# Transformer trunk with gated FFNs, HGRN and gMLP mixers, memory cross-attention

A Trainium2 kernel in raw Bass, and a series of changes to it. Each change is traced through the code, then its result is given.

The kernel runs a trunk of feed-forward, HGRN and gMLP phases on `x`, with keys and values for memory cross-attention written to `k_scratch` and `v_scratch` first. Weight blocks stream through four lanes of `raw`; the scalar engine forms `w_hi`, the vector engine the remainder `w_lo`, and the tensor engine runs each unit of matmuls into `acc[j]`, counted by `unit_done`. In the HGRN phase every head takes four steps `j`, in which the vector, scalar and Pool engines share the rows of `tmp` for the gates, decays and products. All ordering between engines comes from counting semaphores such as `acc_read`, `q_sig`, `q_ready` and `khat_ready`, each raised by the producing instruction and waited on with a value computed from the head or block index.

## The inputs

The reference program's inputs, by name, type and shape:

~~~text
x: float32 [1, 512, 1024]
mem: float32 [1, 256, 1024]
mem_norm: float32 [1024]
lb_logits: float32 [3, 1024]
ffn1_norm: float32 [2, 1024]
ffn1_w_in: float32 [2, 1024, 5632]
ffn1_w_out: float32 [2, 2816, 1024]
mix_norm: float32 [2, 1024]
mem_w_kv: float32 [2, 1024, 2048]
hgrn_w_in: float32 [1, 1024, 5120]
hgrn_gnorm: float32 [1, 128]
hgrn_w_out: float32 [1, 2048, 1024]
gmlp_w_in: float32 [1, 1024, 5120]
gmlp_ln_g: float32 [1, 2048]
gmlp_ln_b: float32 [1, 2048]
gmlp_w_s: float32 [1, 8, 128, 128]
gmlp_b_s: float32 [1, 8, 128]
gmlp_w_out: float32 [1, 3072, 1024]
ffn2_norm: float32 [2, 1024]
ffn2_w_in: float32 [2, 1024, 5632]
ffn2_w_out: float32 [2, 2816, 1024]
final_norm: float32 [1024]
~~~

## The kernel

This version passes the check below. Parts that the changes do not touch are left out, as marked.

~~~python
from contextlib import ExitStack
import numpy as np
import concourse.bass as bass
from concourse import mybir
from concourse.alu_op_type import AluOpType as ALU
F32 = mybir.dt.float32
F32R = mybir.dt.float32r
I32 = mybir.dt.int32
ACT = mybir.ActivationFunctionType
AX_X = mybir.AxisListType.X
P = 128
EPS = 1e-6
D = 1024
DB = D // P
T = 512
MEM = 256
MB = MEM // P
FF = 2816
FB = FF // P
HEADS = 8
CHUNK = 64
NCH = T // CHUNK
TB = T // P
GW = 2048
GB = GW // P
GROUPS = 8
XH = 4
XSCALE = 256 ** -0.5
KU = 8
LANES = 4
VECTORS = (("mem_norm", DB), ("ffn1_norm", 2 * DB), ("mix_norm", 2 * DB), ("ffn2_norm", 2 * DB),
           ("final_norm", DB), ("lb_logits", 3 * DB), ("hgrn_gnorm", 1), ("gmlp_ln_g", GB), ("gmlp_ln_b", GB))
ROWS = {}
# ... lines 34 to 37 left out
NROWS = _at
# ... lines 39 to 42 left out
    def __init__(self, units, groups):
        self.q0, self.g0 = Phase.quad, Phase.group
        self.units, self.groups = units, groups
        Phase.quad += units // LANES
        Phase.group += groups
    @property
    def end_quad(self):
        return self.q0 + self.units // LANES
def hybrid_trunk(nc, a, out):
# ... lines 52 to 58 left out
    LAST_QUAD = Phase.quad
    def blocks_of(w):
        return w.rearrange("(kb p) c -> p kb c", p=P)
# ... lines 62 to 66 left out
    OUT_ROWS = {"ffn_out": [(0, 0, 8), (8, 8, 8), (16, 16, FB - 16)],
                "hgrn_out": [(8, 16, 8), (0, 0, 8)],
                "gmlp_out": [(16, 16, 8), (0, 0, 8), (8, 8, 8)]}
    GAINS = [ROWS["ffn1_norm"], ROWS["mix_norm"], ROWS["ffn2_norm"],
             ROWS["ffn1_norm"] + DB, ROWS["mix_norm"] + DB, ROWS["ffn2_norm"] + DB, ROWS["final_norm"]]
    k_scratch = nc.dram_tensor("k_scratch", (32, P, MEM), F32).ap()
    v_scratch = nc.dram_tensor("v_scratch", (32, P, MEM), F32).ap()
    with ExitStack() as ctx:
        def sb(name, shape, dt=F32):
            return ctx.enter_context(nc.sbuf_tensor(name, shape, dt))
        sems = {}
        def sem(name):
            if name not in sems:
                sems[name] = ctx.enter_context(nc.semaphore(name))
            return sems[name]
        x = sb("x", [P, DB, T])
        with nc.sbuf_tensor("raw", [P, LANES, KU, P], F32) as raw:
# ... lines 84 to 96 left out
        with nc.sbuf_tensor("h_hi", [P, DB, T], F32R) as h_hi, nc.sbuf_tensor("h_lo", [P, DB, T], F32R) as h_lo:
# ... lines 98 to 100 left out
        with nc.sbuf_tensor("act_hi", [P, 24, T], F32R) as act_hi, nc.sbuf_tensor("act_lo", [P, 24, T], F32R) as act_lo:
            pass
        work = sb("work", [P, 48, T])
        acc = [ctx.enter_context(nc.psum_tensor(f"acc{i}", [P, T], F32)) for i in range(LANES)]
        mix = [ctx.enter_context(nc.psum_tensor(f"mix{i}", [P, T], F32)) for i in range(4)]
# ... lines 106 to 113 left out
        def f32(ap):
            return ap.bitcast(F32)
# ... lines 116 to 121 left out
        def stand_alone(eng):
            eng.sem_inc(sem("wait_passed"), 1)
        def ahead(q, j):
            return (q, j + 2) if j + 2 < LANES else (q + 1, j - 2)
        def blocks_ahead(kind, r, g):
            rows = OUT_ROWS[kind]
            return rows[(r + (g >= 2)) % len(rows)][2]
# ... lines 129 to 139 left out
            def __init__(self, layer, phase, kv_at, tmp_at):
                self.layer, self.ph = layer, phase
                self.kT = work[:, kv_at:kv_at + 4, :].rearrange("p b (k m) -> p (b k) m", k=2)
                self.v = work[:, kv_at + 4:kv_at + 8, :].rearrange("p b (k mb c) -> p (b k) mb c", k=2, mb=MB)
                self.qT = work[:, tmp_at:tmp_at + 4, :]
                self.p = work[:, tmp_at + 4:tmp_at + 6, :].rearrange("p b (k m) -> p (b k) m", k=2)
                self.pT = work[:, tmp_at + 6:tmp_at + 8, :]
            def load(self, pool):
                pool.wait_ge(unit_done, LANES * self.ph.q0)
                for j in range(LANES):
                    pool.wait_ge(sem(f"k_stored{j}"), 16 * 8)
                    pool.wait_ge(sem(f"kv_stored{j}"), 16 * 8)
                b = 16 * self.layer
                pool.dma_start(self.kT, k_scratch[b:b + DB].rearrange("b p m -> p b m")).then_inc(sem("kv_loaded"), 16)
                pool.dma_start(self.v.rearrange("p b mb c -> p b (mb c)"),
                               v_scratch[b + DB:b + 2 * DB].rearrange("b p m -> p b m")).then_inc(sem("kv_loaded"), 16)
# ... lines 156 to 222 left out
            def scalar(self, act, s):
                if s % 2 == 1 and s >= 5 and (s - 5) // 2 < XH:
                    h = (s - 5) // 2
                    n = XH * self.layer + h
                    act.wait_ge(sem("pv_done"), n + 1)
                    for dv in range(2):
                        act.activation(act_hi[:, 16 + 2 * h + dv, :], mix[2 + dv][:],
                                       ACT.Copy).then_inc(sem("o_mem_hi"), 1)
                if s % 2 == 1 and s >= 3 and (s - 3) // 2 < XH:
                    h = (s - 3) // 2
                    n = XH * self.layer + h
                    act.wait_ge(sem("neg_max_ready"), n + 1)
                    if n:
                        act.wait_ge(sem("p_turned"), n)
                    for tb in range(TB):
                        act.activation(self.p[:, tb, :], mix[tb // 2][:, (tb % 2) * MEM:(tb % 2 + 1) * MEM], ACT.Exp,
                                       bias=small[:, 4 + tb:5 + tb], scale=XSCALE,
                                       accum_out=small[:, 8 + tb:9 + tb]).then_inc(sem("exp_done"), 1)
                if s % 2 == 0 and s >= 4 and (s - 4) // 2 < XH:
                    h = (s - 4) // 2
                    n = XH * self.layer + h
                    act.wait_ge(sem("p_turned"), n + 1)
                    if n:
                        act.wait_ge(sem("pv_done"), n)
                    for mb in range(MB):
                        act.activation(self.pT[:, mb, :], mix[2 + mb][:], ACT.Copy).then_inc(sem("pT_ready"), 1)
        class Hgrn:
            def __init__(self, phase):
                self.ph = phase
                (self.q, self.k, self.b, self.eb, self.enb, self.qdec, self.kinv,
                 self.khat) = (work[:, 8 + i, :] for i in range(8))
                self.vT, self.sg, self.khat_t, self.v_t, self.a_m = (work[:, 32 + i, :] for i in range(5))
                self.state = work[:, 37:39, :].rearrange("p b t -> p (b t)")
                self.mask = pair[:, 0, :].bitcast(I32)
                self.restart = pair[:, 1, :]
                self.decay = small[:, 16:16 + NCH]
                self.lb = small[:, 24:32]
                self.one_less_lb = small[:, 32:40]
            def tensor(self, pe, h, j, finish):
# ... lines 262 to 304 left out
                if j == 3:
                    pe.wait_ge(sem("o_squared"), n + 1)
                    pe.matmul(mix[2][:], ones[:], tmp[:, 4, :], start=True, stop=True).then_inc(sem("oss_done"), 1)
            def unit_of(self, h, j):
                return LANES * (self.ph.q0 + 2 + h) + j
            def vector(self, dve, h, j, own, mixer, finish):
                n = h - 1
                if j == 0:
                    if mixer:
                        dve.wait_ge(sem("khat_ready"), n + 1)
                        dve.wait_ge(unit_done, self.unit_of(h, 0))
                        dve.tensor_tensor(tmp[:, 2, :], acc[3][:], rstd[:], ALU.mult).then_inc(acc_read, 1)
                    if finish:
                        dve.wait_ge(sem("o_rstd"), n)
                        dve.scalar_tensor_tensor(tmp[:, 5, :], mix[1][:], vecs[:, ROWS["hgrn_gnorm"]:ROWS["hgrn_gnorm"] + 1],
                                                 tmp[:, 5, :], ALU.mult, ALU.mult).then_inc(sem("o_scaled"), 1)
                    if own:
                        if mixer:
                            dve.wait_ge(sem("q_ready"), n + 1)
                        dve.wait_ge(unit_done, self.unit_of(h, 1))
                        dve.tensor_tensor(tmp[:, 0, :], acc[0][:], rstd[:], ALU.mult).then_inc(acc_read, 1)
                    if mixer:
                        dve.wait_ge(sem("g_den"), n + 1)
                        dve.reciprocal(tmp[:, 3, :], tmp[:, 3, :]).then_inc(sem("g_sig"), 1)
                        dve.wait_ge(sem("a_done"), n + 1)
                        stand_alone(dve)
                        dve.copy_predicated(self.a_m, self.mask, mix[2][:]).then_inc(sem("a_masked"), 1)
                    if finish:
                        dve.wait_ge(sem("o_hi"), n)
                        dve.tensor_tensor(act_lo[:, h - 2, :], tmp[:, 4, :], f32(act_hi[:, h - 2, :]),
                                          ALU.subtract).then_inc(sem("o_lo"), 1)
                if j == 2:
                    if own:
                        dve.wait_ge(unit_done, self.unit_of(h, 2))
                        if mixer:
                            dve.wait_ge(sem("g_ready"), n + 1)
                        dve.tensor_tensor(tmp[:, 2, :], acc[1][:], rstd[:], ALU.mult).then_inc(acc_read, 1)
                    if mixer:
                        dve.wait_ge(sem("kv_done"), n + 1)
                        for c in range(NCH - 1):
# ... lines 345 to 348 left out
                            else:
                                dve.wait_ge(sem("state_done"), (NCH - 1) * n + c)
                                dve.scalar_tensor_tensor(dst, self.state[:, P * (c - 1):P * c], self.decay[:, c:c + 1],
                                                         kv_c, ALU.mult, ALU.add).then_inc(sem("state_done"), 1)
                    if own:
                        lb, one_less = bass.ds(24 + h, 1), bass.ds(32 + h, 1)
                        dve.wait_ge(sem("f_den"), h + 1)
                        dve.reciprocal(tmp[:, 3, :], tmp[:, 3, :]).then_inc(sem("f_sig"), 1)
                        dve.wait_ge(sem("f_sig"), h + 1)
                        dve.tensor_scalar(tmp[:, 3, :], tmp[:, 3, :], small[:, one_less], small[:, lb], ALU.mult,
                                          ALU.add).then_inc(sem("f_ready"), 1)
                if j == 3 and own:
                    dve.wait_ge(unit_done, self.unit_of(h, 3))
                    dve.tensor_tensor(self.vT, acc[2][:], rstd[:], ALU.mult).then_inc(acc_read, 1)
                    dve.wait_ge(sem("logf_ready"), h + 1)
                    dve.tensor_tensor_scan(self.b, self.restart, tmp[:, 2, :], 0.0, ALU.mult,
                                           ALU.add).then_inc(sem("b_ready"), 1)
                    dve.wait_ge(sem("b_ready"), h + 1)
                    b3 = self.b.rearrange("p (c t) -> p c t", t=CHUNK)
                    dve.tensor_tensor(tmp[:, 2, :].rearrange("p (c t) -> p c t", t=CHUNK),
                                      b3[:, :, CHUNK - 1:CHUNK].to_broadcast([P, NCH, CHUNK]), b3,
                                      ALU.subtract).then_inc(sem("rest_ready"), 1)
                    dve.wait_ge(sem("eb_ready"), h + 1)
                    dve.tensor_copy(self.decay.rearrange("p (c o) -> p c o", o=1),
                                    self.eb.rearrange("p (c t) -> p c t",
                                                      t=CHUNK)[:, :, CHUNK - 1:CHUNK]).then_inc(sem("decay_ready"), 1)
                    dve.wait_ge(sem("q_den"), h + 1)
                    dve.reciprocal(tmp[:, 1, :], tmp[:, 1, :]).then_inc(sem("q_sig"), 1)
            def scalar(self, act, h, j, own, mixer, finish):
                n = h - 1
                g_at = self.ph.g0 + 2 * XH + LANES * h
                if j == 0:
                    if finish:
                        act.wait_ge(sem("oss_done"), n)
                        act.activation(tmp[:, 5, :], mix[2][:], ACT.Ln, bias=small[:, 40:41],
                                       scale=1.0 / P).then_inc(sem("o_log"), 1)
                        act.wait_ge(sem("o_log"), n)
                        act.activation(tmp[:, 5, :], tmp[:, 5, :], ACT.Exp, scale=-0.5).then_inc(sem("o_rstd"), 1)
                    if mixer:
                        act.wait_ge(acc_read, g_at)
                        act.activation(tmp[:, 3, :], tmp[:, 2, :], ACT.Exp, scale=-1.0).then_inc(sem("g_exp"), 1)
                        act.wait_ge(sem("g_exp"), n + 1)
                        act.activation(tmp[:, 3, :], tmp[:, 3, :], ACT.Identity, bias=ones[:, 0:1]).then_inc(sem("g_den"), 1)
                    if own:
                        act.wait_ge(acc_read, g_at + 1)
                        act.activation(tmp[:, 1, :], tmp[:, 0, :], ACT.Exp, scale=-1.0).then_inc(sem("q_exp"), 1)
                        act.wait_ge(sem("q_exp"), h + 1)
                        act.activation(tmp[:, 1, :], tmp[:, 1, :], ACT.Identity, bias=ones[:, 0:1]).then_inc(sem("q_den"), 1)
                    if mixer:
                        act.wait_ge(sem("v_turned"), n + 1)
                        act.activation(self.v_t, mix[3][:], ACT.Copy).then_inc(sem("v_t_ready"), 1)
                        act.wait_ge(sem("khat_turned"), n + 1)
                        act.activation(self.khat_t, mix[0][:], ACT.Copy).then_inc(sem("khat_t_ready"), 1)
                    if finish:
                        act.wait_ge(sem("o_gated"), n)
                        act.activation(act_hi[:, h - 2, :], tmp[:, 4, :], ACT.Copy).then_inc(sem("o_hi"), 1)
                if j == 2 and own:
                    act.wait_ge(acc_read, g_at + 2)
                    act.activation(tmp[:, 3, :], tmp[:, 2, :], ACT.Exp, scale=-1.0).then_inc(sem("f_exp"), 1)
                    act.wait_ge(sem("f_exp"), h + 1)
                    act.activation(tmp[:, 3, :], tmp[:, 3, :], ACT.Identity, bias=ones[:, 0:1]).then_inc(sem("f_den"), 1)
                    act.wait_ge(sem("f_ready"), h + 1)
                    act.activation(tmp[:, 2, :], tmp[:, 3, :], ACT.Ln).then_inc(sem("logf_ready"), 1)
                if j == 3:
                    if mixer:
                        act.wait_ge(sem("o_done"), n + 1)
                        if finish:
                            act.wait_ge(sem("o_lo"), n)
                        act.activation(tmp[:, 4, :], mix[1][:], ACT.Square).then_inc(sem("o_squared"), 1)
                    if own:
                        act.wait_ge(sem("b_ready"), h + 1)
                        act.activation(self.eb, self.b, ACT.Exp).then_inc(sem("eb_ready"), 1)
                        act.activation(self.enb, self.b, ACT.Exp, scale=-1.0).then_inc(sem("enb_ready"), 1)
                        act.wait_ge(sem("rest_ready"), h + 1)
                        act.activation(tmp[:, 2, :], tmp[:, 2, :], ACT.Exp).then_inc(sem("rest_exp"), 1)
            def pool(self, pool, h, j, own, mixer, finish):
                n = h - 1
                if j == 0:
                    if finish:
                        pool.wait_ge(sem("g_ready"), n)
                        pool.wait_ge(sem("o_scaled"), n)
                        pool.tensor_tensor(tmp[:, 4, :], tmp[:, 5, :], self.sg, ALU.mult).then_inc(sem("o_gated"), 1)
                    if mixer:
                        pool.wait_ge(sem("g_sig"), n + 1)
                        if finish:
                            pool.wait_ge(sem("o_gated"), n)
                        pool.tensor_tensor(self.sg, tmp[:, 2, :], tmp[:, 3, :], ALU.mult).then_inc(sem("g_ready"), 1)
                if j == 2 and own:
                    pool.wait_ge(sem("f_ready"), h + 1)
                    stand_alone(pool)
                    pool.tensor_scalar(self.k, tmp[:, 3, :], -1.0, 1.0, ALU.mult, ALU.add).then_inc(sem("k_ready"), 1)
                if j == 3 and own:
                    if mixer:
                        pool.wait_ge(sem("o_done"), n + 1)
                    pool.wait_ge(sem("k_ready"), h + 1)
                    pool.wait_ge(sem("enb_ready"), h + 1)
                    pool.tensor_tensor(self.kinv, self.k, self.enb, ALU.mult).then_inc(sem("qdec_ready"), 1)
                    pool.wait_ge(sem("rest_exp"), h + 1)
                    pool.tensor_tensor(self.khat, self.k, tmp[:, 2, :], ALU.mult).then_inc(sem("khat_ready"), 1)
                    pool.wait_ge(sem("q_sig"), h + 1)
                    pool.tensor_tensor(self.q, tmp[:, 0, :], tmp[:, 1, :], ALU.mult).then_inc(sem("q_ready"), 1)
                    pool.wait_ge(sem("q_ready"), h + 1)
                    pool.tensor_tensor(self.qdec, self.q, self.eb, ALU.mult).then_inc(sem("qdec_ready"), 1)
        class Gmlp:
            def __init__(self, phase):
                self.ph = phase
                self.w_raw = pair[:].rearrange("p b (k s) -> p (b k) s", s=P)
                self.w_turned = pair[:].rearrange("p b (k s) -> p (b k) s", s=P)
                self.row_sums = sq[:].rearrange("p b (k s) -> p (b k) s", s=P)
                self.mean_var = small[:, 48:56].rearrange("p (n z) -> p n z", z=2)
                self.v_rstd = small[:, 56:60]
# ... lines 460 to 601 left out
        def _(sp):
            for mb in range(MB):
                sp.dma_start(mem_raw[:, mb, :], a["mem"][0, mb * P:(mb + 1) * P, :]).then_inc(sem(f"mem_loaded{mb}"), 16)
            def load(q, j, src, nkb=KU, fresh=False):
                if not fresh:
                    sp.wait_ge(unit_done, LANES * q + j - 3)
                    stand_alone(sp)
                sp.dma_start(raw[:, j, 0:nkb, :], src).then_inc(w_loaded[j], 16)
            def cols(block):
                return bass.ds(block * P, P)
            for layer in range(2):
                def kv_body(it, fresh=False):
                    for j in range(LANES):
                        if fresh and j == 3:
                            sp.dma_start(x_raw, a["x"][0].rearrange("(tb p) c -> p tb c", p=P)).then_inc(sem("x_loaded"), 16)
                        load(4 * layer + it, j, kv_w[layer][:, :, cols(LANES * it + j)], fresh=fresh)
                if layer == 0:
                    kv_body(0, fresh=True)
                loop(sp, 1 - layer, 4, kv_body)
            n_ffn = 0
            for kind, ph in phases:
                if kind == "ffn_in":
                    w = ffn_w[n_ffn][0]
                    def body(it):
                        for j in range(LANES):
                            load(ph.q0 + it, j, w[:, :, cols((j % 2) * FB + 2 * it + j // 2)])
                    loop(sp, 0, FB // 2, body)
                elif kind == "hgrn_in":
                    w = hgrn_w[0]
                    def body(it):
                        for j in range(LANES):
                            load(ph.q0 + it, j, w[:, :, cols(4 * DB + LANES * it + j)])
                    loop(sp, 0, 2, body)
                    def body(h):
                        for j in range(LANES):
                            load(ph.q0 + 2 + h, j, w[:, :, cols(DB * j + h)])
                    loop(sp, 0, HEADS, body)
                elif kind == "gmlp_in":
                    w = gmlp_w[0]
                    for first_quad, quads, at in ((0, 2, 2 * GB), (2, 4, GB), (6, 4, 0)):
                        def body(it):
                            for j in range(LANES):
                                load(ph.q0 + first_quad + it, j, w[:, :, cols(at + LANES * it + j)])
                        loop(sp, 0, quads, body)
                else:
                    w = (ffn_w[n_ffn] if kind == "ffn_out" else hgrn_w if kind == "hgrn_out" else gmlp_w)[1]
                    rows = OUT_ROWS[kind]
                    def body(it):
                        for r, (w0, _, nkb) in enumerate(rows):
                            for g in range(LANES):
                                load(ph.q0 + len(rows) * it + r, g, w[:, w0:w0 + nkb, cols(LANES * it + g)], nkb)
                    loop(sp, 0, 2, body)
                    n_ffn += kind == "ffn_out"
            out_v = out[0].rearrange("(tb p) c -> p tb c", p=P)
            for tb in range(TB):
                sp.wait_ge(sem("rows_by_vector" if tb % 2 == 0 else "rows_by_scalar"), tb // 2 + 1)
                sp.dma_start(out_v[:, tb, :], out_rows[:, tb, :]).then_inc(sem("stored"), 16)
            sp.wait_ge(sem("stored"), 16 * TB)
        @block.tensor
        def _(pe):
# ... lines 662 to 669 left out
            pe.wait_ge(sem("gain_loaded"), 16)
            pe.transpose(acc[2][:, 0:DB], vec_rows[0:DB, :], ident[0:DB, 0:DB]).then_inc(sem("vecs_turned"), 1)
            def turn_vectors():
                pe.wait_ge(sem("mem_rstd_wide"), MB)
                for mb in range(MB):
                    pe.matmul(acc[3][:, mb * P:(mb + 1) * P], tmp[:, 5, mb * P:(mb + 1) * P], ident[:], start=True,
                              stop=True)
                pe.wait_ge(sem("rows_loaded"), 16 * (len(VECTORS) - 1))
                pe.transpose(acc[3][:, MEM:MEM + NROWS], vec_rows[0:NROWS, :],
                             ident[0:NROWS, 0:NROWS]).then_inc(sem("vecs_turned"), 1)
            def turn_x(u):
                if u == 0:
                    pe.wait_ge(sem("x_loaded"), 16)
                if u >= 2:
                    pe.wait_ge(sem("x_ready"), u - 1)
                for tb in range(TB):
                    m = pe.transpose(mix[2 + u % 2][:, tb * P:(tb + 1) * P], x_raw[:, tb, u * P:(u + 1) * P], ident[:])
                m.then_inc(sem("x_turned"), 1)
            def unit(q, j, operands, bank, start, stop, each=None):
                pe.wait_ge(w_lo_ready, LANES * q + j + 1)
                last = len(operands) - 1
                for i, (hi, lo) in enumerate(operands):
                    if each:
                        each(i)
                    pe.matmul(bank, w_hi[:, j, i, :], hi, start=(start and i == 0), stop=False)
                    pe.matmul(bank, w_hi[:, j, i, :], lo, start=False, stop=False)
                    m = pe.matmul(bank, w_lo[:, j, i, :], hi, start=False, stop=(stop and i == last))
                m.then_inc(unit_done, 1)
            mem_parts = [(mem_hi[:, k, :], mem_lo[:, k, :]) for k in range(DB)]
            def mem_block(k):
                pe.wait_ge(sem("mem_lo_ready"), k // 2 + 1)
            def kv_turn(q, j, first=False):
                n = LANES * q + j
                pe.wait_ge(acc_read, n + 1)
                if not (first and j < 2):
                    pe.wait_ge(sem("v_staged"), n - 1)
                for mb in range(MB):
                    m = pe.transpose(mix[j % 2][:, mb * P:(mb + 1) * P], tmp[:, j, mb * P:(mb + 1) * P], ident[:])
                m.then_inc(sem("kv_turned"), 1)
            def kv_body(it, first=False):
                for j in range(LANES):
                    if first and j == 2:
                        pe.wait_ge(sem("vecs_ready"), 1)
                    if first and j == 3:
                        pe.wait_ge(sem("vecs_ready"), 2)
                    if not first:
                        pe.wait_ge(acc_read, LANES * it + j - 3)
                    unit(it, j, mem_parts, acc[j][:, 0:MEM], True, True, mem_block if first and j == 0 else None)
                    if first and j == 1:
                        turn_vectors()
                    if j:
                        kv_turn(it, j - 1, first)
                    elif not first:
                        kv_turn(it - 1, 3)
                    if type(it) is int and it < 2:
                        turn_x(LANES * it + j)
# ... lines 726 to 730 left out
            def in_unit(ph, s, it, j, first=False):
                def each(i):
                    pe.wait_ge(h_lo_ready, DB * s + i + 1)
                pe.wait_ge(acc_read, ph.g0 + LANES * it + j - 3)
                unit(ph.q0 + it, j, h_parts, acc[j][:], True, True, each if first and j == 0 else None)
                if first and j == 0:
                    if s == 0:
                        pe.wait_ge(sem("v_staged"), 32)
                    pe.wait_ge(sq_sum_ready, DB * (s + 1))
                    pe.matmul(mix[3][:], ones[:], sq_sum, start=True, stop=True).then_inc(ss_done, 1)
            s = n_ffn = 0
            for i, (kind, ph) in enumerate(phases):
                if kind == "ffn_in":
                    def body(it, first=False):
                        for j in range(LANES):
                            in_unit(ph, s, it, j, first)
# ... lines 747 to 837 left out
        def _(dve):
            def lo(q, j, nkb=KU):
                dve.wait_ge(w_hi_ready, LANES * q + j + 1)
                dve.tensor_tensor(w_lo[:, j, 0:nkb], raw[:, j, 0:nkb], f32(w_hi[:, j, 0:nkb]), ALU.subtract).then_inc(w_lo_ready, 1)
            dve.wait_ge(sem("vecs_turned"), 1)
            dve.tensor_copy(vecs[:, 0:DB], acc[2][:, 0:DB]).then_inc(sem("vecs_ready"), 1)
            dve.wait_ge(sem("vecs_ready"), 1)
            def mem_rest(n):
                pr = slice(2 * n, 2 * n + 2)
                dve.wait_ge(sem("mem_hi_ready"), n + 1)
                dve.tensor_tensor(mem_lo[:, pr, :], mem_g[:, pr, :], f32(mem_hi[:, pr, :]),
                                  ALU.subtract).then_inc(sem("mem_lo_ready"), 1)
            for kb in range(DB):
                dve.wait_ge(sem("mem_turned"), kb // 2 + 1)
                g = ROWS["mem_norm"] + kb
                dve.tensor_scalar(mem_g[:, kb, :], mix[kb // 2][:, (kb % 2) * MEM:(kb % 2 + 1) * MEM], vecs[:, g:g + 1],
                                  None, ALU.mult).then_inc(sem("mem_gained"), 1)
                if kb == 3:
                    lo(0, 0)
                    mem_rest(0)
            for n in range(1, DB // 2):
                mem_rest(n)
            lo(0, 1)
            mss = small[:, 60:62]
            dve.wait_ge(sem("mem_squared"), MB)
            dve.tensor_scalar(mss, mss, 1.0 / D, EPS, ALU.mult, ALU.add).then_inc(sem("mem_var"), 1)
            dve.wait_ge(sem("mem_std"), 1)
            dve.reciprocal(mss, mss).then_inc(sem("mem_rstd"), 1)
            dve.wait_ge(sem("mem_rstd"), 1)
            for mb in range(MB):
                dve.tensor_scalar(tmp[:, 5, mb * P:(mb + 1) * P], ones[:], mss[:, mb:mb + 1], None,
                                  ALU.mult).then_inc(sem("mem_rstd_wide"), 1)
            lo(0, 2)
            dve.wait_ge(sem("vecs_turned"), 2)
            dve.tensor_copy(rstd[:, 0:MEM], acc[3][:, 0:MEM]).then_inc(sem("mem_rstd_ready"), 1)
            dve.tensor_copy(vecs[:], acc[3][:, MEM:MEM + NROWS]).then_inc(sem("vecs_ready"), 1)
            dve.wait_ge(sem("mem_rstd_ready"), 1)
            def take_x(u):
                dve.wait_ge(sem("x_turned"), u + 1)
                dve.tensor_copy(x[:, u, :], mix[2 + u % 2][:]).then_inc(sem("x_ready"), 1)
            def lower_bounds():
# ... lines 879 to 886 left out
                dve.wait_ge(sem("lb_exp"), 1)
                dve.tensor_tensor(top, e[0], e[1], ALU.add).then_inc(sem("lb_step"), 1)
                dve.wait_ge(sem("lb_step"), 3)
                dve.tensor_tensor(top, top, e[2], ALU.add).then_inc(sem("lb_step"), 1)
                dve.wait_ge(sem("lb_step"), 4)
                dve.reciprocal(top, top).then_inc(sem("lb_step"), 1)
                dve.wait_ge(sem("lb_step"), 5)
                dve.tensor_tensor(small[:, 24:32], e[0], top, ALU.mult).then_inc(sem("lb_step"), 1)
                dve.wait_ge(sem("lb_step"), 6)
                dve.tensor_scalar(small[:, 32:40], small[:, 24:32], -1.0, 1.0, ALU.mult, ALU.add).then_inc(sem("lb_step"), 1)
                dve.wait_ge(sem("lb_step"), 7)
            def gained(s, m_, t):
                g = GAINS[s] + m_
                dve.tensor_scalar(t, x[:, m_, :], vecs[:, bass.ds(g, 1)], None, ALU.mult).then_inc(xg_ready, 1)
            def h_rest(s, m_, t):
                dve.wait_ge(h_hi_ready, DB * s + m_ + 1)
                dve.tensor_tensor(h_lo[:, m_, :], t, f32(h_hi[:, m_, :]), ALU.subtract).then_inc(h_lo_ready, 1)
            def kv_body(it, first=False):
                def take(j):
                    dve.wait_ge(unit_done, LANES * it + j + 1)
                    if not first:
                        dve.wait_ge(sem(f"k_stored{j}"), 16 * it)
                        dve.wait_ge(sem("kv_turned"), LANES * it + j - 3)
                    dve.tensor_tensor(tmp[:, j, 0:MEM], acc[j][:, 0:MEM], rstd[:, 0:MEM], ALU.mult).then_inc(acc_read, 1)
                    if type(it) is int and it < 2:
                        take_x(LANES * it + j)
                for j in range(LANES):
                    if first and j == 1:
                        lo(0, 3)
                    if j:
                        take(j - 1)
                    if j == 1:
                        dve.wait_ge(sem("x_ready"), it + 1)
                        gained(0, it, tmp[:, 4, :])
                    if j == 2:
                        h_rest(0, it, tmp[:, 4, :])
                    if not (first and j < 2):
                        lo(*ahead(it, j))
                take(3)
            kv_body(0, first=True)
            kv_body(1)
            lower_bounds()
            loop(dve, 2, 8, kv_body)
            def norm_stats(s):
                dve.wait_ge(ss_done, s + 1)
                dve.tensor_scalar(rstd[:], mix[3][:], 1.0 / D, EPS, ALU.mult, ALU.add).then_inc(var_ready, 1)
                dve.wait_ge(std_ready, s + 1)
                dve.reciprocal(rstd[:], rstd[:]).then_inc(rstd_ready, 1)
                dve.wait_ge(rstd_ready, s + 1)
            s = n_ffn = 0
            for i, (kind, ph) in enumerate(phases):
                if kind == "ffn_in":
# ... lines 939 to 942 left out
                    def body(it, first=False):
                        f0 = FB * n_ffn + 2 * it
                        def gate(j):
                            dve.wait_ge(unit_done, LANES * (ph.q0 + it) + j + 1)
                            dve.tensor_tensor(tmp[:, j, :], acc[j][:], rstd[:], ALU.mult).then_inc(acc_read, 1)
                        def up(j):
                            gate(j)
# ... lines 950 to 1029 left out
                        def take(g):
                            m_, t = LANES * it + g, tmp[:, 4 + g % 2, :]
                            dve.wait_ge(unit_done, LANES * (ph.q0 + nr * it + nr - 1) + g + 1)
                            dve.scalar_tensor_tensor(x[:, m_, :], acc[g][:], scale, x[:, m_, :], ALU.mult,
                                                     ALU.add).then_inc(acc_read, 1)
                            dve.wait_ge(acc_read, ph.g0 + m_ + 1)
                            if final and m_ >= 2:
                                dve.wait_ge(sem("out_turned"), m_ - 1)
                            gained(s, m_, t)
                            if not final:
                                h_rest(s, m_, t)
# ... lines 1041 to 1075 left out
            dve.wait_ge(ss_done, s + 1)
            dve.tensor_scalar(fin, acc[0][:, 0:TB], 1.0 / D, EPS, ALU.mult, ALU.add).then_inc(var_ready, 1)
            dve.wait_ge(std_ready, s + 1)
            dve.reciprocal(fin, fin).then_inc(rstd_ready, 1)
            dve.wait_ge(rstd_ready, s + 1)
            dve.wait_ge(sem("out_staged"), DB)
            for tb in (0, 2):
                dve.tensor_scalar(out_rows[:, tb, :], out_rows[:, tb, :], fin[:, tb:tb + 1], None,
                                  ALU.mult).then_inc(sem("rows_by_vector"), 1)
        @block.scalar
        def _(act):
            act.dma_start(vec_rows[0:DB, :], a["mem_norm"].rearrange("(r c) -> r c", c=P)).then_inc(sem("gain_loaded"), 16)
            act.preload_act_table(ACT.Sqrt)
            def hi(q, j, nkb=KU):
                act.wait_ge(w_loaded[j], 16 * (q + 1))
                act.activation(w_hi[:, j, 0:nkb], raw[:, j, 0:nkb], ACT.Copy).then_inc(w_hi_ready, 1)
            hi(0, 0)
            for n in range(DB // 2):
                pr = slice(2 * n, 2 * n + 2)
                act.wait_ge(sem("mem_gained"), 2 * n + 2)
                act.activation(mem_hi[:, pr, :], mem_g[:, pr, :], ACT.Copy).then_inc(sem("mem_hi_ready"), 1)
            hi(0, 1)
            for mb in range(MB):
                act.wait_ge(sem(f"mem_loaded{mb}"), 16)
                act.activation(mem_junk, mem_raw[:, mb, :], ACT.Square,
                               accum_out=small[:, 60 + mb:61 + mb]).then_inc(sem("mem_squared"), 1)
                act.wait_ge(sem("mem_squared"), mb + 1)
            act.wait_ge(sem("mem_var"), 1)
            act.activation(small[:, 60:62], small[:, 60:62], ACT.Sqrt).then_inc(sem("mem_std"), 1)
            def h_top(s, m_, t):
                act.wait_ge(xg_ready, DB * s + m_ + 1)
                act.activation(h_hi[:, m_, :], t, ACT.Copy).then_inc(h_hi_ready, 1)
            def kv_body(it, first=False):
                def take(q, j, first):
                    act.wait_ge(sem("kv_turned"), LANES * q + j + 1)
                    if not first:
                        act.wait_ge(sem(f"kv_stored{j}"), 16 * q)
                    act.activation(tmp[:, j, MEM:2 * MEM], mix[j % 2][:, 0:MEM], ACT.Copy).then_inc(sem("v_staged"), 1)
                for j in range(LANES):
                    if first and j == 1:
                        hi(0, 3)
                    if j == 1:
                        h_top(0, it, tmp[:, 4, :])
                        if not first:
                            take(it - 1, 3, type(it) is int and it == 1)
                    if j >= 2:
                        take(it, j - 2, first)
                    if not (first and j == 1):
                        hi(*ahead(it, j))
                take(it, 2, first)
            kv_body(0, first=True)
            kv_body(1)
            act.wait_ge(sem("lb_shifted"), 3)
            act.activation(small[:, 72:96], small[:, 72:96], ACT.Exp).then_inc(sem("lb_exp"), 1)
            loop(act, 2, 8, kv_body)
            act.wait_ge(sem("kv_turned"), 32)
            act.wait_ge(sem("kv_stored3"), 16 * 7)
            act.activation(tmp[:, 3, MEM:2 * MEM], mix[1][:, 0:MEM], ACT.Copy).then_inc(sem("v_staged"), 1)
            def root(s):
                act.wait_ge(var_ready, s + 1)
                act.activation(rstd[:], rstd[:], ACT.Sqrt).then_inc(std_ready, 1)
# ... lines 1137 to 1216 left out
                        def take(g):
                            m_, t = LANES * it + g, tmp[:, 4 + g % 2, :]
                            if not final:
                                h_top(s, m_, t)
                            else:
                                act.wait_ge(sem("out_turned"), m_ + 1)
                                act.activation(out_rows[:, :, m_ * P:(m_ + 1) * P],
                                               mix[g][:].rearrange("p (tb c) -> p tb c", tb=TB),
                                               ACT.Copy).then_inc(sem("out_staged"), 1)
# ... lines 1226 to 1265 left out
        def _(pool):
            pool.memset(ident[:], 0.0).then_inc(sem("consts"), 1)
            pool.memset(ones[:], 1.0).then_inc(sem("consts"), 1)
            pool.wait_ge(sem("consts"), 2)
            pool.affine_select(out=ident[:], in_=ident[:], compare_op=ALU.not_equal, fill=1.0, base=0,
                               pattern=[[-1, P]], channel_multiplier=1).then_inc(sem("consts"), 1)
            pool.memset(small[:, 40:41], EPS).then_inc(sem("consts"), 1)
            at = DB
            for name, n in VECTORS[1:]:
                v = a[name]
                flat = v if len(v.shape) == 1 else v.rearrange("l c -> (l c)")
                pool.dma_start(vec_rows[at:at + n, :], flat.rearrange("(r c) -> r c", c=P)).then_inc(sem("rows_loaded"), 16)
                at += n
            mask, restart = pair[:, 0, :].bitcast(I32), pair[:, 1, :]
            pool.memset(mask, 1).then_inc(sem("masks"), 1)
            pool.memset(restart, 1.0).then_inc(sem("masks"), 1)
            pool.memset(sq_sum, 0.0).then_inc(sem("masks"), 1)
            pool.wait_ge(sem("masks"), 3)
            m4 = mask.rearrange("p (n t) -> p n t", n=TB)
# ... lines 1285 to 1288 left out
            pool.affine_select(out=late, in_=late, compare_op=ALU.is_ge, fill=0, base=-CHUNK,
                               pattern=[[0, TB], [0, CHUNK]], channel_multiplier=1).then_inc(sem("masks"), 1)
            pool.memset(restart.rearrange("p (c t) -> p c t", t=CHUNK)[:, :, 0:1], 0.0).then_inc(sem("masks"), 1)
            def squares(s, m_, source, count):
                pool.wait_ge(source, count)
# ... lines 1294 to 1296 left out
                pool.wait_ge(sq_ready, DB * s + m_ + 1)
                pool.tensor_tensor(sq_sum, sq_sum, sq_one, ALU.add).then_inc(sq_sum_ready, 1)
            def store_k(q, j):
                pool.wait_ge(acc_read, LANES * q + j + 1)
                stand_alone(pool)
                pool.dma_start(k_scratch[LANES * q + j], tmp[:, j, 0:MEM]).then_inc(sem(f"k_stored{j}"), 16)
            def store_v(q, j):
                pool.wait_ge(sem("v_staged"), LANES * q + j + 1)
                stand_alone(pool)
                pool.dma_start(v_scratch[LANES * q + j], tmp[:, j, MEM:2 * MEM]).then_inc(sem(f"kv_stored{j}"), 16)
            def kv_body(it, first=False):
                for j in range(LANES):
                    if j == 3:
                        squares(0, it, sem("x_ready"), it + 1)
                    if j == 0:
                        if not first:
                            store_v(it - 1, 3)
                    store_k(it, j)
                    if j:
                        store_v(it, j - 1)
# ... lines 1317 to 1327 left out
                    def body(h, finish=True):
                        for j in range(LANES):
                            hg.pool(pool, h, j, True, True, finish)
# ... lines 1331 to 1357 left out
_INS = ["x", "mem", "mem_norm", "lb_logits", "ffn1_norm", "ffn1_w_in", "ffn1_w_out", "mix_norm", "mem_w_kv",
        "hgrn_w_in", "hgrn_gnorm", "hgrn_w_out", "gmlp_w_in", "gmlp_ln_g", "gmlp_ln_b", "gmlp_w_s", "gmlp_b_s",
        "gmlp_w_out", "ffn2_norm", "ffn2_w_in", "ffn2_w_out", "final_norm"]
_OUTS = [((1, T, D), "float32")]
def kernel(**inputs):
# ... lines 1363 to 1366 left out
    for name in _INS:
        arr = np.ascontiguousarray(inputs[name])
        arrays[f"in_{name}_dram"] = arr
        args[name] = nc.dram_tensor(f"in_{name}_dram", arr.shape, mybir.dt.from_np(arr.dtype),
                                    kind="ExternalInput").ap()
    outs = []
    for i, (shape, dtype) in enumerate(_OUTS):
        dt = mybir.dt.from_np(np.dtype(dtype))
        outs.append(nc.dram_tensor(f"out_{i}_dram", shape, dt, kind="ExternalOutput").ap())
# ... lines 1376 to 1379 left out
~~~

## The check

Each version is built for the chip and then run in the instruction-level simulator with its race detector on. The run must end, and the outputs must be finite and agree with the reference within bounds. A version can fail by a data race (a PSUM bank conflict among them), a semaphore race, a deadlock, NaN or inf, wrong values, a read of memory that it has not written, or a refusal by the build. The simulator fills memory that was never written with NaN and refuses most reads of bytes that still belong to an earlier tile.

## Change 1, to the kernel above

~~~diff
--- before.py
+++ after.py
@@ -433,7 +433,13 @@
                         if finish:
                             pool.wait_ge(sem("o_gated"), n)
                         pool.tensor_tensor(self.sg, tmp[:, 2, :], tmp[:, 3, :], ALU.mult).then_inc(sem("g_ready"), 1)
+                if j == 1 and own:
+                    pool.wait_ge(sem("q_sig"), h + 1)
+                    pool.tensor_tensor(self.q, tmp[:, 0, :], tmp[:, 1, :], ALU.mult).then_inc(sem("q_ready"), 1)
                 if j == 2 and own:
+                    pool.wait_ge(sem("f_exp"), h + 1)
+                    stand_alone(pool)
+                    pool.tensor_scalar(tmp[:, 3, :], tmp[:, 3, :], 1.0, None, ALU.add).then_inc(sem("f_den"), 1)
                     pool.wait_ge(sem("f_ready"), h + 1)
                     stand_alone(pool)
                     pool.tensor_scalar(self.k, tmp[:, 3, :], -1.0, 1.0, ALU.mult, ALU.add).then_inc(sem("k_ready"), 1)
@@ -441,14 +447,13 @@
                     if mixer:
                         pool.wait_ge(sem("o_done"), n + 1)
                     pool.wait_ge(sem("k_ready"), h + 1)
+                    pool.wait_ge(sem("eb_ready"), h + 1)
+                    pool.wait_ge(sem("q_ready"), h + 1)
+                    pool.tensor_tensor(self.qdec, self.q, self.eb, ALU.mult).then_inc(sem("qdec_ready"), 1)
                     pool.wait_ge(sem("enb_ready"), h + 1)
                     pool.tensor_tensor(self.kinv, self.k, self.enb, ALU.mult).then_inc(sem("qdec_ready"), 1)
                     pool.wait_ge(sem("rest_exp"), h + 1)
                     pool.tensor_tensor(self.khat, self.k, tmp[:, 2, :], ALU.mult).then_inc(sem("khat_ready"), 1)
-                    pool.wait_ge(sem("q_sig"), h + 1)
-                    pool.tensor_tensor(self.q, tmp[:, 0, :], tmp[:, 1, :], ALU.mult).then_inc(sem("q_ready"), 1)
-                    pool.wait_ge(sem("q_ready"), h + 1)
-                    pool.tensor_tensor(self.qdec, self.q, self.eb, ALU.mult).then_inc(sem("qdec_ready"), 1)
         class Gmlp:
             def __init__(self, phase):
                 self.ph = phase
~~~

The change makes the Pool engine form `self.q` in its `j == 1` step, form `qdec` before `kinv`, and add 1.0 to `tmp[:, 3, :]` with an `f_den` increment at `j == 2`. Two things are to be checked: whether each head's `tmp[:, 3, :]` gets 1.0 exactly once before its `f_den` reciprocal, and whether `q_sig` can reach `h + 1` while Pool waits at `j == 1`.

At `j == 2` the scalar engine still runs its `ACT.Identity` with `bias=ones[:, 0:1]` on `tmp[:, 3, :]` and raises `f_den`; Pool now adds a second 1.0 and raises it again. Head 0's reciprocal waits for `f_den` at 1, which the scalar engine supplies while Pool is held at `j == 1`. It sees 1.0 once, but each head now counts 2.

`q_sig` is raised at the end of the vector engine's `j == 3`, behind `logf_ready`, `b_ready`, `eb_ready` and `q_den`. In head 0 the vector and scalar engines supply these, so Pool is released, and `f_ready` is already 1.

Pool then issues its add on `tmp[:, 3, :]`. Its next wait, `pool.wait_ge(sem("f_ready"), h + 1)`, was met before that add, and the product into `self.k` reads the same row. The add raises only `f_den`, on which Pool never waits. By the Trainium skill's GPSIMD Engine Reference, an instruction's completion holds back only what waits on its semaphore. The read races with the write; even in order `self.k` would be -f, not 1 - f.

Verdict: it fails with a data race.

Result: the version failed with a data race.

~~~text
RaceCondition: Single-core race (core 0)
READ(tmp) without proper synchronization with prior op WRITE(tmp) which is Pool instruction #125, but this READ is only synchronized with Pool instructions through #120.
Prior Instruction I-11734 :  PL TensorScalarPtr out=[dt.float32@tmp_set+1536:[[3072, 128], [1, 512]]] in=[dt.float32@tmp_set+1536:[[3072, 128], [1, 512]], 1] op0=AluOpType.add reverse0=False op1=AluOpType.bypass reverse1=False apply_transpose=False is_tensor_scalar_addr=False is_scalar_tensor_tensor=False is_tensor_tensor_scan=False negate_second_output=False  update:S[f_den]++1
[cut]
~~~

## Change 2, to the kernel above

~~~diff
--- before.py
+++ after.py
@@ -324,15 +324,18 @@
                         dve.wait_ge(unit_done, self.unit_of(h, 1))
                         dve.tensor_tensor(tmp[:, 0, :], acc[0][:], rstd[:], ALU.mult).then_inc(acc_read, 1)
                     if mixer:
-                        dve.wait_ge(sem("g_den"), n + 1)
-                        dve.reciprocal(tmp[:, 3, :], tmp[:, 3, :]).then_inc(sem("g_sig"), 1)
                         dve.wait_ge(sem("a_done"), n + 1)
                         stand_alone(dve)
                         dve.copy_predicated(self.a_m, self.mask, mix[2][:]).then_inc(sem("a_masked"), 1)
+                        dve.wait_ge(sem("g_den"), n + 1)
+                        dve.reciprocal(tmp[:, 3, :], tmp[:, 3, :]).then_inc(sem("g_sig"), 1)
                     if finish:
                         dve.wait_ge(sem("o_hi"), n)
                         dve.tensor_tensor(act_lo[:, h - 2, :], tmp[:, 4, :], f32(act_hi[:, h - 2, :]),
                                           ALU.subtract).then_inc(sem("o_lo"), 1)
+                if j == 1 and own:
+                    dve.wait_ge(sem("q_den"), h + 1)
+                    dve.reciprocal(tmp[:, 1, :], tmp[:, 1, :]).then_inc(sem("q_sig"), 1)
                 if j == 2:
                     if own:
                         dve.wait_ge(unit_done, self.unit_of(h, 2))
@@ -370,10 +373,7 @@
                                       ALU.subtract).then_inc(sem("rest_ready"), 1)
                     dve.wait_ge(sem("eb_ready"), h + 1)
                     dve.tensor_copy(self.decay.rearrange("p (c o) -> p c o", o=1),
-                                    self.eb.rearrange("p (c t) -> p c t",
-                                                      t=CHUNK)[:, :, CHUNK - 1:CHUNK]).then_inc(sem("decay_ready"), 1)
-                    dve.wait_ge(sem("q_den"), h + 1)
-                    dve.reciprocal(tmp[:, 1, :], tmp[:, 1, :]).then_inc(sem("q_sig"), 1)
+                                    self.eb.rearrange("p (c t) -> p c t", t=CHUNK)[:, :, CHUNK - 1:CHUNK]).then_inc(sem("decay_ready"), 1)
             def scalar(self, act, h, j, own, mixer, finish):
                 n = h - 1
                 g_at = self.ph.g0 + 2 * XH + LANES * h
@@ -387,13 +387,9 @@
                     if mixer:
                         act.wait_ge(acc_read, g_at)
                         act.activation(tmp[:, 3, :], tmp[:, 2, :], ACT.Exp, scale=-1.0).then_inc(sem("g_exp"), 1)
-                        act.wait_ge(sem("g_exp"), n + 1)
-                        act.activation(tmp[:, 3, :], tmp[:, 3, :], ACT.Identity, bias=ones[:, 0:1]).then_inc(sem("g_den"), 1)
                     if own:
                         act.wait_ge(acc_read, g_at + 1)
                         act.activation(tmp[:, 1, :], tmp[:, 0, :], ACT.Exp, scale=-1.0).then_inc(sem("q_exp"), 1)
-                        act.wait_ge(sem("q_exp"), h + 1)
-                        act.activation(tmp[:, 1, :], tmp[:, 1, :], ACT.Identity, bias=ones[:, 0:1]).then_inc(sem("q_den"), 1)
                     if mixer:
                         act.wait_ge(sem("v_turned"), n + 1)
                         act.activation(self.v_t, mix[3][:], ACT.Copy).then_inc(sem("v_t_ready"), 1)
@@ -405,8 +401,6 @@
                 if j == 2 and own:
                     act.wait_ge(acc_read, g_at + 2)
                     act.activation(tmp[:, 3, :], tmp[:, 2, :], ACT.Exp, scale=-1.0).then_inc(sem("f_exp"), 1)
-                    act.wait_ge(sem("f_exp"), h + 1)
-                    act.activation(tmp[:, 3, :], tmp[:, 3, :], ACT.Identity, bias=ones[:, 0:1]).then_inc(sem("f_den"), 1)
                     act.wait_ge(sem("f_ready"), h + 1)
                     act.activation(tmp[:, 2, :], tmp[:, 3, :], ACT.Ln).then_inc(sem("logf_ready"), 1)
                 if j == 3:
@@ -424,16 +418,30 @@
             def pool(self, pool, h, j, own, mixer, finish):
                 n = h - 1
                 if j == 0:
+                    if mixer:
+                        pool.wait_ge(sem("g_exp"), n + 1)
+                        stand_alone(pool)
+                        pool.tensor_scalar(tmp[:, 3, :], tmp[:, 3, :], 1.0, None, ALU.add).then_inc(sem("g_den"), 1)
                     if finish:
                         pool.wait_ge(sem("g_ready"), n)
                         pool.wait_ge(sem("o_scaled"), n)
                         pool.tensor_tensor(tmp[:, 4, :], tmp[:, 5, :], self.sg, ALU.mult).then_inc(sem("o_gated"), 1)
+                    if own:
+                        pool.wait_ge(sem("q_exp"), h + 1)
+                        stand_alone(pool)
+                        pool.tensor_scalar(tmp[:, 1, :], tmp[:, 1, :], 1.0, None, ALU.add).then_inc(sem("q_den"), 1)
                     if mixer:
                         pool.wait_ge(sem("g_sig"), n + 1)
                         if finish:
                             pool.wait_ge(sem("o_gated"), n)
                         pool.tensor_tensor(self.sg, tmp[:, 2, :], tmp[:, 3, :], ALU.mult).then_inc(sem("g_ready"), 1)
+                if j == 1 and own:
+                    pool.wait_ge(sem("q_sig"), h + 1)
+                    pool.tensor_tensor(self.q, tmp[:, 0, :], tmp[:, 1, :], ALU.mult).then_inc(sem("q_ready"), 1)
                 if j == 2 and own:
+                    pool.wait_ge(sem("f_exp"), h + 1)
+                    stand_alone(pool)
+                    pool.tensor_scalar(tmp[:, 3, :], tmp[:, 3, :], 1.0, None, ALU.add).then_inc(sem("f_den"), 1)
                     pool.wait_ge(sem("f_ready"), h + 1)
                     stand_alone(pool)
                     pool.tensor_scalar(self.k, tmp[:, 3, :], -1.0, 1.0, ALU.mult, ALU.add).then_inc(sem("k_ready"), 1)
@@ -441,14 +449,13 @@
                     if mixer:
                         pool.wait_ge(sem("o_done"), n + 1)
                     pool.wait_ge(sem("k_ready"), h + 1)
+                    pool.wait_ge(sem("eb_ready"), h + 1)
+                    pool.wait_ge(sem("q_ready"), h + 1)
+                    pool.tensor_tensor(self.qdec, self.q, self.eb, ALU.mult).then_inc(sem("qdec_ready"), 1)
                     pool.wait_ge(sem("enb_ready"), h + 1)
                     pool.tensor_tensor(self.kinv, self.k, self.enb, ALU.mult).then_inc(sem("qdec_ready"), 1)
                     pool.wait_ge(sem("rest_exp"), h + 1)
                     pool.tensor_tensor(self.khat, self.k, tmp[:, 2, :], ALU.mult).then_inc(sem("khat_ready"), 1)
-                    pool.wait_ge(sem("q_sig"), h + 1)
-                    pool.tensor_tensor(self.q, tmp[:, 0, :], tmp[:, 1, :], ALU.mult).then_inc(sem("q_ready"), 1)
-                    pool.wait_ge(sem("q_ready"), h + 1)
-                    pool.tensor_tensor(self.qdec, self.q, self.eb, ALU.mult).then_inc(sem("qdec_ready"), 1)
         class Gmlp:
             def __init__(self, phase):
                 self.ph = phase
~~~

The change moves the three add-one steps from the scalar engine to Pool, reorders the masking and `g_sig` reciprocal, and moves the q reciprocal and product to `j == 1`. Two things are to be checked: whether the `g_den`, `o_gated`, `q_den` and `g_sig` waits can be met in each engine's new order, and whether the earlier write of `self.q` follows every read of the previous head's value.

On the vector engine `j == 0` now runs: gate write, `o_scaled`, q write, `a_done`, `g_den`, `g_sig`, `o_hi`. The gate and q writes precede `a_done`, so the scalar engine's `acc_read` waits at `g_at` and `g_at + 1` are met and `g_exp` and `q_exp` follow. Pool needs only `g_exp` for `g_den`, then `g_ready` at `n` from the previous head and `o_scaled` for `o_gated`, then `q_exp` for `q_den`. Its `g_sig` wait comes after all three, and the scalar engine's `o_hi` stands, as before, behind `v_turned`, `khat_turned` and `o_gated`. None of these waits closes a circle. `f_den` gets one increment per head, from Pool.

Head h-1's `self.q` is read by the `self.qdec` product, which Pool now issues ahead of `kinv` and `khat`, after waiting for `q_ready` and `eb_ready`. The vector engine takes `khat_ready` at `n + 1` at `j == 0`, and only later raises `q_sig` to `h + 1`, which the new write awaits. The Trainium skill's GPSIMD Engine Reference has an instruction complete only when all eight cores have, and each core takes instructions in order. The read is finished.

Verdict: it passes the check.

Result: the version passed the check.

## Change 3, on top of change 2

~~~diff
--- before.py
+++ after.py
@@ -319,8 +319,6 @@
                         dve.scalar_tensor_tensor(tmp[:, 5, :], mix[1][:], vecs[:, ROWS["hgrn_gnorm"]:ROWS["hgrn_gnorm"] + 1],
                                                  tmp[:, 5, :], ALU.mult, ALU.mult).then_inc(sem("o_scaled"), 1)
                     if own:
-                        if mixer:
-                            dve.wait_ge(sem("q_ready"), n + 1)
                         dve.wait_ge(unit_done, self.unit_of(h, 1))
                         dve.tensor_tensor(tmp[:, 0, :], acc[0][:], rstd[:], ALU.mult).then_inc(acc_read, 1)
                     if mixer:
@@ -373,7 +371,10 @@
                                       ALU.subtract).then_inc(sem("rest_ready"), 1)
                     dve.wait_ge(sem("eb_ready"), h + 1)
                     dve.tensor_copy(self.decay.rearrange("p (c o) -> p c o", o=1),
-                                    self.eb.rearrange("p (c t) -> p c t", t=CHUNK)[:, :, CHUNK - 1:CHUNK]).then_inc(sem("decay_ready"), 1)
+                                    self.eb.rearrange("p (c t) -> p c t",
+                                                      t=CHUNK)[:, :, CHUNK - 1:CHUNK]).then_inc(sem("decay_ready"), 1)
+                    dve.wait_ge(sem("q_den"), h + 1)
+                    dve.reciprocal(tmp[:, 1, :], tmp[:, 1, :]).then_inc(sem("q_sig"), 1)
             def scalar(self, act, h, j, own, mixer, finish):
                 n = h - 1
                 g_at = self.ph.g0 + 2 * XH + LANES * h
~~~

The change drops the vector engine's `q_ready` wait before it writes `tmp[:, 0, :]` and adds a reciprocal of `tmp[:, 1, :]` with a `q_sig` increment at `j == 3`. Two things are to be checked: whether Pool's read of `tmp[:, 0, :]` is finished before that write, and whether `q_sig` at `h + 1` marks head `h`'s `tmp[:, 1, :]` as final.

In head 0 Pool forms `self.q` at `j == 1`, raising `q_ready` to 1. At `j == 3` it passes `pool.wait_ge(sem("q_ready"), h + 1)` before issuing `qdec`, `kinv` and `khat`. Head 1 on the vector engine opens with `dve.wait_ge(sem("khat_ready"), n + 1)`, a wait for 1. Pool has therefore read `tmp[:, 0, :]` before the new write, and the first place holds.

The vector engine now raises `q_sig` twice per head, at `j == 1` and in the added lines at `j == 3`, so head 0 leaves it at 2. In head 1 Pool adds 1.0 to `tmp[:, 1, :]`, raises `q_den` to 2, passes `g_sig` at 1, and reaches `pool.wait_ge(sem("q_sig"), h + 1)`. That asks for 2, which head 0's second reciprocal has already given.

Head 1's own reciprocal of `tmp[:, 1, :]` raises `q_sig` to 3 and stands behind the `g_sig` reciprocal on the vector queue. `g_sig` does not cover it. Pool's product reads `tmp[:, 1, :]` while that reciprocal may still be writing it: a data race, with an uninverted denominator possible in `self.q`.

Verdict: it fails with a data race.

Result: the version failed with a data race.

~~~text
RaceCondition: Single-core race (core 0)
READ(tmp) without proper synchronization with prior op WRITE(tmp) which is DVE instruction #379, but this READ is only synchronized with DVE instructions through #377.
Prior Instruction I-8198 : DVE Reciprocal wait:S[q_den]>=2 out=[dt.float32@tmp_set+512:[[3072, 128], [1, 512]]] in=[dt.float32@tmp_set+512:[[3072, 128], [1, 512]]]  update:S[q_sig]++1
Current Instruction I-11744 :  PL TensorTensor wait:S[q_sig]>=2 out=[dt.float32@work_set+4096:[[24576, 128], [1, 512]]] in=[dt.float32@tmp_set:[[3072, 128], [1, 512]], dt.float32@tmp_set+512:[[3072, 128], [1, 512]]] op=AluOpType.mult  update:S[q_ready]++1
~~~

## Change 4, on top of change 2

~~~diff
--- before.py
+++ after.py
@@ -319,8 +319,6 @@
                         dve.scalar_tensor_tensor(tmp[:, 5, :], mix[1][:], vecs[:, ROWS["hgrn_gnorm"]:ROWS["hgrn_gnorm"] + 1],
                                                  tmp[:, 5, :], ALU.mult, ALU.mult).then_inc(sem("o_scaled"), 1)
                     if own:
-                        if mixer:
-                            dve.wait_ge(sem("q_ready"), n + 1)
                         dve.wait_ge(unit_done, self.unit_of(h, 1))
                         dve.tensor_tensor(tmp[:, 0, :], acc[0][:], rstd[:], ALU.mult).then_inc(acc_read, 1)
                     if mixer:
~~~

The change removes the vector engine's `q_ready` wait ahead of the write of `tmp[:, 0, :]` at `j == 0`. Two things are to be checked: whether the remaining `khat_ready` wait implies that Pool's product into `self.q` has finished reading `tmp[:, 0, :]`, and whether the scalar engine's next write of `tmp[:, 1, :]`, gated by `acc_read`, still follows that product.

In the version it starts from, Pool forms `self.q` from `tmp[:, 0, :]` and `tmp[:, 1, :]` at `j == 1` and raises `q_ready` by one per head. At `j == 3` of the same head it executes `pool.wait_ge(sem("q_ready"), h + 1)`, and only then issues `qdec`, `kinv` and `khat`. `khat_ready` also rises by one per head. When the vector engine, in head h, passes `dve.wait_ge(sem("khat_ready"), n + 1)` with `n + 1` = h, heads 0 to h-1 have completed their products. That wait is under `mixer`, which the removed one also required, and stands ahead of the q write, so `tmp[:, 0, :]` is free.

The scalar engine writes `tmp[:, 1, :]` with `ACT.Exp` after `act.wait_ge(acc_read, g_at + 1)`. Head h's gate write brings `acc_read` to `g_at`, and its q write brings it to `g_at + 1`. That q write was issued after the `khat_ready` wait, so the scalar engine inherits the order: product, `q_ready`, `khat_ready`, q write, `ACT.Exp`. Neither row is overwritten before Pool has read it.

Verdict: it passes the check.

Result: the version passed the check.

## Change 5, to the kernel above

~~~diff
--- before.py
+++ after.py
@@ -319,8 +319,6 @@
                         dve.scalar_tensor_tensor(tmp[:, 5, :], mix[1][:], vecs[:, ROWS["hgrn_gnorm"]:ROWS["hgrn_gnorm"] + 1],
                                                  tmp[:, 5, :], ALU.mult, ALU.mult).then_inc(sem("o_scaled"), 1)
                     if own:
-                        if mixer:
-                            dve.wait_ge(sem("q_ready"), n + 1)
                         dve.wait_ge(unit_done, self.unit_of(h, 1))
                         dve.tensor_tensor(tmp[:, 0, :], acc[0][:], rstd[:], ALU.mult).then_inc(acc_read, 1)
                     if mixer:
~~~

The change removes the vector engine's `q_ready` wait ahead of the write of `tmp[:, 0, :]` at `j == 0`. Two things are to be checked: whether the `khat_ready` wait orders that write after Pool's product into `self.q` has read `tmp[:, 0, :]`, and whether the scalar engine's next write of `tmp[:, 1, :]`, gated by `acc_read`, follows the same product.

In this kernel Pool's `j == 3` for head 0 issues `kinv`, then `khat`, which raises `khat_ready` to 1. Only after that comes `pool.wait_ge(sem("q_sig"), h + 1)` and the product that reads `tmp[:, 0, :]` and `tmp[:, 1, :]` and raises `q_ready`. The vector engine raises `q_sig` with the last instruction of its own `j == 3` and goes on to head 1. There it takes `khat_ready` at 1, writes `tmp[:, 2, :]`, waits on `unit_done` for the bank `acc[0]`, and writes `tmp[:, 0, :]`.

`khat_ready` is raised by an instruction issued ahead of the product, so it tells nothing of the product's read. `q_sig` lets the product start; it does not show it finished. The write of `tmp[:, 0, :]` races with Pool's read, and head 0's `self.q` can take head 1's values.

The scalar engine's `ACT.Exp` into `tmp[:, 1, :]` waits for `acc_read` at `g_at + 1`, an increment of that same vector write. It inherits the missing order and is a second fault, met later because it needs the write's increment first.

Verdict: it fails with a data race.

Result: the version failed with a data race.

~~~text
RaceCondition: Single-core race (core 0)
WRITE(tmp) without proper synchronization with prior op READ(tmp) which is Pool instruction #127, but this WRITE is only synchronized with Pool instructions through #126.
Prior Instruction I-11737 :  PL TensorTensor wait:S[q_sig]>=1 out=[dt.float32@work_set+4096:[[24576, 128], [1, 512]]] in=[dt.float32@tmp_set:[[3072, 128], [1, 512]], dt.float32@tmp_set+512:[[3072, 128], [1, 512]]] op=AluOpType.mult  update:S[q_ready]++1
Current Instruction I-8187 : DVE TensorTensor wait:S[unit_done]>=113 out=[dt.float32@tmp_set:[[3072, 128], [1, 512]]] in=[dt.float32@acc0_set:[[512, 128], [1, 512]], dt.float32@rstd_set:[[512, 128], [1, 512]]] op=AluOpType.mult  update:S[acc_read]++1
~~~
